# A change to a kernel

A Trainium2 kernel in raw Bass. Each change is traced through the code before it is run; then its result is given, and at the end why.

## The inputs

From the reference program:

~~~python
D_MODEL = 1024
BATCH = 1
SEQ = 512
DEPTH = 2
N_META = 16
NORM_EPS = 1e-6
SSM_D_INNER = 2 * D_MODEL
SSM_HEAD_DIM = 64
SSM_HEADS = SSM_D_INNER // SSM_HEAD_DIM
SSM_GROUPS = 4
SSM_HEADS_PER_GROUP = SSM_HEADS // SSM_GROUPS
SSM_STATE = 128
SSM_CONV = 4
SSM_CHUNK = 256
SSM_CONV_DIM = SSM_D_INNER + 2 * SSM_GROUPS * SSM_STATE
SSM_IN_DIM = SSM_D_INNER + SSM_CONV_DIM + SSM_HEADS
SB_HEAD_DIM = 64
SB_HEADS = D_MODEL // SB_HEAD_DIM
SB_WIDTH = SB_HEADS * SB_HEAD_DIM
SB_Q_BLOCK = 128
D_FF = 256 * ((8 * D_MODEL // 3 + 255) // 256)
FFN_CONV = 3
CHUNK = 64
LEFT_CHUNKS = 8
BAND = LEFT_CHUNKS + 1
ATTN_HEAD_DIM = 64
ATTN_HEADS = D_MODEL // ATTN_HEAD_DIM
MAX_REL = 256
DN_HEAD_DIM = 128
DN_HEADS = D_MODEL // DN_HEAD_DIM
DN_WIDTH = DN_HEADS * DN_HEAD_DIM
CONV_K = 4
D_FF_2 = 4 * D_MODEL
EPS = 1e-6
N_MIXERS = 2
N_ATTN_LAYERS = (DEPTH + 1) // 2
N_DN_LAYERS = DEPTH // 2
_drawn_inputs = setup_inputs
def setup_inputs(seed=0):
    out = dict(first_inputs(seed))
    for name, value in second_inputs(seed + 1).items():
        if name != "x":
            out[name + "_2"] = value
    return out
def setup_inputs(seed=0):
    import zlib
    import numpy as np
    out = dict(_drawn_inputs(seed))
    spreads = {}
    factors = {'kv_norm': 4.79,
     'sb_norm': 8.0,
     'ffn_norm': 2.884,
     'ffn_conv_b': 2.796,
     'attn_norm_2': 8.0,
     'attn_rel_bias_2': 4.111,
     'dn_norm_2': 3.619,
     'dn_head_norm_2': 6.276,
     'mlp_norm_2': 3.118,
     'final_norm_2': 2.872}
    for name, (base, spread) in spreads.items():
        noise = np.random.default_rng([zlib.crc32(name.encode()), seed]).standard_normal(out[name].shape)
        drawn = base * np.exp(spread * noise) if base else spread * noise
        out[name] = jnp.asarray(drawn.astype(out[name].dtype))
    for name, factor in factors.items():
        out[name] = (out[name] * factor).astype(out[name].dtype)
    return out
~~~

## The kernel

This version passes the check below. Parts that the changes do not touch are left out, as marked.

~~~python
from contextlib import ExitStack
import concourse.bass as bass
from concourse import mybir
F32 = mybir.dt.float32
F32R = mybir.dt.float32r
ACT = mybir.ActivationFunctionType
ALU = mybir.AluOpType
AX = mybir.AxisListType.X
P = 128
D = 1024
KT = D // P
META = 16
SEQ = 512
LA = META + SEQ
EPS = 1e-6
SSM_IN = 2048
GROUPS = 4
SSM_HEADS = 32
HPG = SSM_HEADS // GROUPS
# ... lines 20 to 65 left out
LBLK = [(128 * i, min(P, LA - 128 * i), LA - 128 * i) for i in range(5)]
# ... lines 67 to 71 left out
SBANK = [[(0, 0, 0, 416), (1, 400, 416, 112)], [(1, 0, 128, 400)], [(2, 0, 256, 272)],
         [(2, 272, 384, 144)], [(2, 416, 512, 16)]]
def build_program(nc, slabs, params, x_in, rel_in, consts_in, out):
    ctx = ExitStack()
    with ctx:
        sems = {}
        def S(name):
            if name not in sems:
                sems[name] = ctx.enter_context(nc.semaphore(name))
            return sems[name]
# ... lines 82 to 94 left out
        xl, _ = place("x_lo", [P, KT, LA], F32R)
        A_SIZE = 2 * KT * LA * 4
# ... lines 97 to 101 left out
        X, X0 = place("mix_x", [P, 16, LA])
        B, B0 = place("mix_b", [P, 5, D])
        z_t = sb("z_t", XT, LA, at=M0)
        bc_t = sb("bc_t", 8, LA, at=B0)
# ... lines 106 to 112 left out
        sqb, SQB_AT = place("sqb", [P, LA])
# ... lines 114 to 117 left out
        ident = cst[:, 0:P]
# ... lines 119 to 125 left out
        t1, T1_AT = place("t1", [P, 2, LA])
        t2, T2_AT = place("t2", [P, 2, LA])
        C0 = cursor[0]
        C_SIZE = nc.sbuf_usable_end - C0
        ps = ctx.enter_context(nc.psum_tensor("ps", [P, 8, 512], F32))
        def scratch(prefix, start, size):
            at = [start]
            def take(name, *shape, dt=F32):
                at[0] = (at[0] + 31) // 32 * 32
                n = 4
                for s in shape:
                    n *= s
                at[0] += n
                assert at[0] <= start + size, (prefix, name, at[0] - start - size)
                return sb(prefix + name, *shape, dt=dt, at=at[0] - n)
# ... lines 141 to 157 left out
        def slab_hi(act, s, i=0):
            n = s + AHEAD
            act.wait_ge(S(f"w_loaded{n % RING}"), 16 * (n // RING + 1) + 16 * i)
            act.activation(w_high[:, n % RING, :], w_raw[:, n % RING, :], ACT.Copy).then_inc(S("w_hi"), 1)
        def slab_lo(dve, s, i=0):
            n = s + AHEAD
            dve.wait_ge(S("w_hi"), n + 1 + 4 * i)
            dve.tensor_tensor(w_low[:, n % RING, :], w_raw[:, n % RING, :],
                              w_high[:, n % RING, :].bitcast(F32), ALU.subtract).then_inc(S("w_lo"), 1)
# ... lines 167 to 180 left out
        def gemm(pe, name, hi, lo, T, blocks=KT, ready=None, between=None, norm=None):
            s0, t0, kgs = SLAB0[name], TILE0[name], KGS[name]
            def body(j, i):
                slot, kg = (s0 + j) % RING, j % kgs
                tslot = (t0 + j // kgs) % 2
                pe.wait_ge(S("w_lo"), s0 + j + 1 + 4 * i)
# ... lines 187 to 226 left out
        def gemm_lead(pe, name, hi, lo, k, ready, T):
            s0, t0 = SLAB0[name], TILE0[name]
# ... lines 229 to 234 left out
            for j in range(2):
                pe.wait_ge(S("w_lo"), s0 + j + 1)
# ... lines 237 to 240 left out
            for j in range(2, KT):
                pe.wait_ge(S("w_lo"), s0 + j + 1)
# ... lines 243 to 246 left out
        def take_scaled(dve, name, j, i, dst, T, scale=None):
            dve.wait_ge(S("slab_done"), SLAB0[name] + j + 1 + 4 * i)
            src = ps_tile((TILE0[name] + j) % 2, T)
# ... lines 250 to 254 left out
        def conv_taps(dve, name, j, i, width, wcol, conv0, T, skip=0):
            src, acc = pad[:, j % 2, :], cacc[:, j % 2, 0:T]
            off = 4 - width + skip
            dve.wait_ge(S("tile_taken"), taken(name, j, i))
            dve.tensor_scalar(acc, src[:, off:off + T], wcol(0), None, ALU.mult).then_inc(S("conv"), 1)
            for k in range(1, width):
                dve.wait_ge(S("conv"), conv0 + width * j + k + width * 4 * i)
                dve.scalar_tensor_tensor(acc, src[:, off + k:off + k + T], wcol(k), acc,
                                         ALU.mult, ALU.add).then_inc(S("conv"), 1)
# ... lines 264 to 272 left out
        def split_lo(dve, xi, kt, gain, T, gk=0):
            dve.wait_ge(S("x_hi"), KT * xi + kt + 1)
            dve.scalar_tensor_tensor(xl[:, kt, 0:T], hv(kt, T), gain_col(gain, gk + kt),
                                     xh[:, kt, 0:T].bitcast(F32), ALU.mult, ALU.subtract).then_inc(S("x_lo"), 1)
        def residual_dve(dve, name, T, split=None, join=False):
            s0, kgs = SLAB0[name], KGS[name]
            for u in range(KT):
# ... lines 280 to 283 left out
                dve.wait_ge(S("slab_done"), s0 + (u + 1) * kgs)
                dve.tensor_tensor(cut(hv(u, T), T), ps_tile((TILE0[name] + u) % 2, T), cut(hv(u, T), T),
                                  ALU.add).then_inc(S("tile_taken"), 1)
# ... lines 287 to 294 left out
        def join_square(act, u):
            if u >= 3:
                act.wait_ge(S("join_sum"), u - 2)
            dst = t1[:, 0, 0:SEQ] if u == 0 else cacc[:, u % 2, 0:SEQ]
            act.activation(dst, hv(u, SEQ), ACT.Square, scale=col("final_norm", u)).then_inc(S("join_sq"), 1)
        def join_add(dve, u):
# ... lines 301 to 303 left out
            dve.tensor_tensor(t1[:, 0, 0:SEQ], t1[:, 0, 0:SEQ], cacc[:, u % 2, 0:SEQ], ALU.add).then_inc(S("join_sum"), 1)
        def residual_act(act, name, T, n=None, split=None, join=False, first=0):
            s0, kgs = SLAB0[name], KGS[name]
            for u in range(KT):
# ... lines 308 to 317 left out
                elif n == 9:
# ... lines 319 to 324 left out
                    act.activation(hv(u, T), hv(u, T), ACT.Copy, scale=col("final_norm_2", u)).then_inc(S("y_gain"), 1)
        def square_of(kt):
            return sqa if kt == 0 else (sqb, rvar)[kt % 2]
        def square(act, n, kt, T):
# ... lines 329 to 333 left out
            act.activation(square_of(kt)[:, 0:T], hv(kt, T), ACT.Square).then_inc(S("squares"), 1)
        def stats_pool(pool, n, T):
            for kt in range(1, KT if n < 9 else KT - 1):
# ... lines 337 to 339 left out
                pool.tensor_tensor(sqa[:, 0:T], sqa[:, 0:T], square_of(kt)[:, 0:T], ALU.add).then_inc(S("sumsq"), 1)
# ... lines 341 to 370 left out
        def ffn_dve(dve, layer, n, split):
# ... lines 372 to 375 left out
            for r, k in enumerate(FFN_ROUNDS):
# ... lines 377 to 380 left out
                def hid_lo(q, i):
                    dve.wait_ge(S("mid_hi"), mid0 + q + 1 + 2 * i)
                    dve.tensor_tensor(tile_of(ml, q + 2 * i, TD), t1[:, q, 0:TD], tile_of(mh, q + 2 * i, TD).bitcast(F32),
                                      ALU.subtract).then_inc(S("mid_lo"), 1)
                def body(j, i):
# ... lines 386 to 393 left out
                    if j % 2:
                        dve.wait_ge(S("conv"), conv0 + 3 * (j + 1) + 12 * i)
                        dve.wait_ge(S("gate"), g0 + q + 1 + 2 * i)
                        dve.scalar_tensor_tensor(t1[:, q, 0:TD], cacc[:, 1, 0:TD], rcol("ffn_conv_b", tile, 4 * i),
                                                 t2[:, q, 0:TD], ALU.add, ALU.mult).then_inc(S("hidden"), 1)
# ... lines 399 to 405 left out
        def ffn_act(act, layer, n, n_next, split):
# ... lines 407 to 410 left out
            for r, k in enumerate(FFN_ROUNDS):
# ... lines 412 to 416 left out
                def body(j, i):
# ... lines 418 to 424 left out
                    else:
                        act.wait_ge(S("hidden"), g0 + q + 1 + 2 * i)
                        act.activation(tile_of(mh, q + 2 * i, TD), t1[:, q, 0:TD], ACT.Copy).then_inc(S("mid_hi"), 1)
# ... lines 428 to 435 left out
        def mlp_dve(dve, layer, n, split):
            stats_dve(dve, n)
            for r in range(MT // KT):
                name = f"mlp{layer}_up{r}"
                mid0, u0 = MID0[f"mlp{layer}"] + KT * r, 32 * layer + KT * r
                def hid_lo(j, i):
                    dve.wait_ge(S("mid_hi"), mid0 + j + 1 + 4 * i)
                    dve.wait_ge(S("squared"), u0 + j + 1 + 4 * i)
                    dve.tensor_tensor(ml[:, bass.ds(j + 4 * i, 1), 0:SEQ].rearrange("p a t -> p (a t)"),
                                      t2[:, j % 2, 0:SEQ],
                                      mh[:, bass.ds(j + 4 * i, 1), 0:SEQ].rearrange("p a t -> p (a t)").bitcast(F32),
                                      ALU.subtract).then_inc(S("mid_lo"), 1)
# ... lines 448 to 461 left out
        def mlp_act(act, layer, n, n_next, split):
            stats_act(act, n, SEQ)
            for r in range(MT // KT):
                name = f"mlp{layer}_up{r}"
                def body(j, i):
                    slab_hi(act, SLAB0[name] + j, i)
                    act.wait_ge(S("tile_taken"), taken(name, j, i))
                    act.activation(mh[:, bass.ds(j + 4 * i, 1), 0:SEQ].rearrange("p a t -> p (a t)"),
                                   t1[:, j % 2, 0:SEQ], ACT.Square).then_inc(S("mid_hi"), 1)
                steps(act, name, body)
                residual_act(act, f"mlp{layer}_down{r}", SEQ, n_next if r == 3 else None, split if r == 3 else None)
        def softplus_act(act, sem, base, x, bias, e, l):
# ... lines 474 to 477 left out
            act.activation(l, e, ACT.Ln, bias=1.0).then_inc(sem, 1)
        def softplus_dve(dve, sem, base, act_sem, act_val, x, bias, e, l, u, m, dst, first=1, last=9):
# ... lines 480 to 497 left out
        def scaled_stage_dve(dve, name, dst, T, scale=None):
# ... lines 499 to 510 left out
        def conv_stage_act(act, name, first, bname, conv0, T, dst):
            def body(j, i):
# ... lines 513 to 515 left out
                act.activation(dst(j + 4 * i), cacc[:, j % 2, 0:T], ACT.Silu, **kw).then_inc(S("conv_used"), 1)
# ... lines 517 to 519 left out
        def vtok_pe(pe, src, T, sem, base, first, bank=4):
# ... lines 521 to 530 left out
        def vtok_dve(dve, dst, T, first, bank=4):
            for i in range(-(-T // P)):
# ... lines 533 to 535 left out
                dve.tensor_copy(dst[0:n, i, :].rearrange("p (a n) -> p a n", a=2), ps[0:n, b:b + 2, :])\
                   .then_inc(S("vtok_taken"), 1)
        take = scratch("ssd_", PAD_AT, nc.sbuf_usable_end - PAD_AT)
        dec = take("decay", 4, SEQ)
        cbm = take("cb", 2, SEQ)
        gsq1 = take("gsq1", LA)
        take = scratch("ssdc_", C0, C_SIZE)
        a_two = take("a_two", LA, dt=F32R)
        sel_r = take("sel", P, dt=F32R)
        later_r = take("later", P, dt=F32R)
        dt_in = take("dt_in", LA)
        ext = sb("ssdc_ext", SSM_HEADS, META, at=C0 + (LA + 2 * P) * 4)
        take = scratch("ssda_", A0, A_SIZE)
        x_tok = take("x_tok", 2, 5, 512)
# ... lines 550 to 556 stand in the diff
        pick_r = take("pick", SSM_HEADS, dt=F32R)
        w_tok = take("w_tok", 3, SSM_HEADS)
        e_tot = take("e_tot", 2, SSM_HEADS)
        cbx = take("cb_ext", GROUPS, META)
        cbc = take("cb_corner", GROUPS, META)
        into = sb("ssd_into", 2, LA - P, at=CST_AT + 4 * 4 * P)
        corner = sb("ssd_corner", SSM_HEADS, META, at=RVAR_AT)
        gsq = [sqa, gsq1]
        dt_rows, a_rows = rvar, sqb
# ... lines 566 to 571 stand in the diff
        Y_BANK, E_BANK, PREP_BANK = 2, 6, 7
        CB, BT, X_T, U = 0, 1, 2, 7
        PREPS = 10
        FIRST_BANK = (4, 7, 0, 1, 2, 3, 7, 0, 1, 7)
        BEFORE_Y = {2: (BT,), 3: (X_T,), 4: (X_T + 2,), 5: (X_T + 3,), 6: (U + 1,), 7: (U + 2,)}
        AFTER_Y = {1: (CB,), 3: (X_T + 1,), 5: (X_T + 4, U)}
        FIRST_OUT = 16
        Z0, Z_T = SLAB0["z"], TILE0["z"]
        OUT_S, OUT_T = SLAB0["ssd_out0"], TILE0["ssd_out0"]
        def packed(i, t):
            return LOFF[i] + t - LBLK[i][0]
# ... lines 583 to 588 left out
        def prep_bank(g, k):
            return PREP_BANK if g else FIRST_BANK[k]
        def heads8(ap):
            return ap.rearrange("p (e d) -> p e d", e=HPG)
# ... lines 593 to 596 left out
        def ssd_pe(pe):
# ... lines 598 to 601 left out
                pe.wait_ge(S("w_lo"), Z0 + j + 1)
                pe.wait_ge(S("tile_taken"), Z_T + j + 1)
                blocks_pe(pe, Z0 + j, 2 * ((Z_T + j) % 2), xh, xl, 0, KT, 0, True, True).then_inc(S("slab_done"), 1)
            def rows_to_tokens():
                for g in range(GROUPS):
                    pe.matmul(ps[:, 6, 320 + META * g:336 + META * g], bc_t[:, g, 384:SEQ], bc_t[:, GROUPS + g, SEQ:LA],
                              start=True, stop=True)
                for g in range(GROUPS):
# ... lines 610 to 619 stand in the diff
            def bcast(hh):
                if hh >= 2:
                    pe.wait_ge(S("ssd_exp"), bc_no(hh - 2))
                b0, pick = bc_bank(hh), pick_r[:, hh:hh + 1].to_broadcast((P, P))
                pe.matmul(ps[:, b0, :], pick, a_two[:, 0:SEQ], start=True, stop=False, skip_group_check=True)
                mm = pe.matmul(ps[:, b0, :].rearrange("p (a t) -> p a t", a=4), sel_r[:],
                               later_r[:].rearrange("p (a t) -> p a t", a=1).to_broadcast((P, 4, P)),
                               start=False, stop=True, skip_group_check=True)
                mm.then_inc(S("ssd_bc"), 1)
            def bcast_pair(p):
                if p:
                    pe.wait_ge(S("ssd_exp"), into_no(p - 1))
                else:
                    pe.wait_ge(S("ssd_split"), 6)
                pe.matmul(ps[:, E_BANK, 0:LA - P], pick2[:, p % 2, :], a_two[:, P:LA], start=True, stop=True).then_inc(S("ssd_bc"), 1)
            def prep(g, k):
                b = prep_bank(g, k)
                if g:
                    pe.wait_ge(S("ssd_prep_taken"), PREPS * g + k)
                if k == CB:
                    for s0, n, _ in LBLK[:4]:
                        mm = pe.matmul(ps[:, b, s0:s0 + P], bc_t[:, g, s0:s0 + P], bc_t[:, GROUPS + g, s0:s0 + P],
                                       start=True, stop=True)
                elif k == BT:
                    for c in range(3):
                        mm = pe.transpose(ps[:, b, P * c:P * c + P], bc_t[:, g, P * c:P * c + P], ident[:])
                elif k < U:
                    s0, n, _ = LBLK[k - X_T]
                    for f in range(4):
                        mm = pe.transpose(ps[0:n, b, P * f:P * f + P], X[:, 4 * g + f, s0:s0 + n], ident[:])
                else:
                    c = k - U
                    pe.wait_ge(S("ssd_xw"), 3 * g + c + 1)
                    mm = pe.matmul(ps[:, b, :], bc_t[:, g, P * c:P * c + P], st_t[:, g % 2, c, :], start=True, stop=True)
                mm.then_inc(S("ssd_prep"), 1)
            def y_pair(p):
# ... lines 656 to 659 left out
                if p % 4 == 0:
                    pe.wait_ge(S("ssd_prep_taken"), PREPS * g + U)
# ... lines 662 to 672 left out
                if p % 4 == 0:
                    pe.wait_ge(S("ssd_prep_taken"), PREPS * (g + 1))
# ... lines 675 to 679 left out
            def group_sum(g, b0):
                pe.wait_ge(S("ssd_gsq"), 7 * (g + 1))
                for k, (c, m) in enumerate(halves(LA)):
                    mm = pe.matmul(ps[:, b0 + k, 0:m], ones[:, 0:P], gsq[g % 2][:, c:c + m], start=True, stop=True)
                mm.then_inc(S("ssd_gsum"), 1)
# ... lines 685 to 692 left out
            for j in range(XT):
# ... lines 694 to 696 left out
                if j == 11:
                    prep(0, CB)
                    pe.wait_ge(S("ssd_tok"), 2)
                    prep(0, BT)
                if j == 13:
                    pe.wait_ge(S("ssd_split"), 4)
                    pe.wait_ge(S("ssd_prep_taken"), CB + 1)
                    bcast(0)
                    bcast(1)
# ... lines 706 to 717 stand in the diff
                if hh + 2 < SSM_HEADS:
                    bcast(hh + 2)
                    if hh % 2 == 0:
                        bcast_pair(hh // 2 + 1)
                if g + 1 < GROUPS:
                    for k in BEFORE_Y.get(e, ()):
                        prep(g + 1, k)
                if hh >= FIRST_OUT:
# ... lines 726 to 737 left out
            for w in range(SSM_HEADS - FIRST_OUT, 4 * KT):
                if w == SSM_HEADS - FIRST_OUT:
                    pe.wait_ge(S("ssd_y_taken"), SSM_HEADS // 2)
# ... lines 741 to 743 left out
                if w == 20:
                    pe.wait_ge(S("ssd_exp"), 3 * SSM_HEADS // 2)
                    group_sum(GROUPS - 1, 4)
        def ssd_act(act):
            for kt in range(KT):
# ... lines 749 to 751 left out
                act.activation(first_square(kt), h[:, kt, :], ACT.Square).then_inc(S("squares"), 1)
# ... lines 753 to 764 left out
            def factors():
                act.wait_ge(S("ssd_tok"), 3)
# ... lines 767 to 769 left out
                act.activation(v, v, ACT.Exp).then_inc(S("ssd_split"), 1)
# ... lines 771 to 783 left out
            def decay_into(p):
# ... lines 785 to 787 left out
                if p >= 2:
                    act.wait_ge(S("ssd_gated"), 2 * (p - 2) + 1)
                act.activation(into[:, p % 2, :], ps[:, E_BANK, 0:LA - P], ACT.Exp).then_inc(S("ssd_exp"), 1)
            def group_factor(g, b0):
                act.wait_ge(S("ssd_gsum"), g + 1)
                if g:
                    act.wait_ge(S("ssd_grs"), g)
                    act.wait_ge(S("hg_full"), 4 * g)
                act.activation(cut(rstd[:], LA), ps[:, b0:b0 + 2, 0:264], ACT.Ln, scale=1.0 / 512, bias=eps_col[:])\
                   .then_inc(S("ssd_gln"), 1)
                act.wait_ge(S("ssd_gln"), g + 1)
                act.activation(rstd[:], rstd[:], ACT.Exp, scale=-0.5).then_inc(S("ssd_grs"), 1)
            def group_hi(g, f):
# ... lines 801 to 806 stand in the diff
                if j == 2:
                    act.preload_act_table_set("natural_log_exp_and_others")
                    softplus_act(act, sem, 0, dt_in[R2, :], col("ssd_dt_bias", 0, R2), row_e, row_l)
                    act.activation(nega[R2, :], col("ssd_a_log", 0, R2), ACT.Exp).then_inc(sem, 1)
                    for rows, k in ((R32, 0), (R_LO, SSM_HEADS), (R_NONE, 0)):
                        act.activation(pick_r[rows, :], ident[rows, k:k + SSM_HEADS], ACT.Copy)
# ... lines 813 to 827 stand in the diff
            for hh in range(SSM_HEADS):
                g, e = hh // HPG, hh % HPG
                if hh + 2 < SSM_HEADS:
# ... lines 831 to 836 stand in the diff
                    group_factor(g - 1, 0)
# ... lines 838 to 843 stand in the diff
                if w == 20:
                    group_factor(GROUPS - 1, 4)
                    for f in range(4):
                        group_hi(GROUPS - 1, f)
                if w >= 3 * KT:
                    split_hi(act, 1, 1, w - 3 * KT, "ffn_norm", LA, 0)
                    square(act, 1, w - 3 * KT, LA)
        def ssd_dve(dve):
# ... lines 852 to 862 left out
            def step_size(first, last):
                softplus_dve(dve, sem, 0, S("ssd_softplus"), 3, dt_in[R2, :], col("ssd_dt_bias", 0, R2), row_e, row_l,
                             row_u, row_m, dt_rows[R2, :], first, last)
            def decay_rows():
                dve.wait_ge(S("ssd_softplus"), 4)
                dve.tensor_scalar(nega[R2, :], nega[R2, :], -1.0, None, ALU.mult).then_inc(sem, 1)
                dve.wait_ge(sem, 10)
                dve.tensor_scalar(row_u, dt_rows[R2, :], nega[R2, :], None, ALU.mult).then_inc(sem, 1)
                dve.wait_ge(sem, 11)
                dve.wait_ge(S("sumsq"), 7)
                for t0, n in CHUNK:
                    op = dve.tensor_tensor_scan(a_rows[R2, t0:t0 + n], ones[R2, 0:n], row_u[:, t0:t0 + n], 0.0,
                                                ALU.mult, ALU.add)
# ... lines 876 to 881 stand in the diff
                for c in range(3):
                    dve.tensor_scalar(end_rows[:, c, :], head, a_rows[R32, P * c + P - 1:P * c + P], None, ALU.mult)
# ... lines 884 to 898 stand in the diff
                dve.wait_ge(S("ssd_tok"), 1)
                dve.tensor_tensor(w_tok[:].rearrange("p c h -> p (c h)"), ps[:, 6, 160:256],
                                  a_tok[:, 0:3, :].rearrange("p c h -> p (c h)"), ALU.subtract)
                for t, n, i in ((ext, P, 3), (corner, META, 4)):
                    dve.tensor_tensor(t[0:n, :, :], ps[0:n, 5, :].rearrange("p (h t) -> p h t", h=SSM_HEADS),
                                      a_tok[0:n, i, :].rearrange("p (h o) -> p h o", o=1)
                                      .to_broadcast((n, SSM_HEADS, META)), ALU.subtract)
                dve.tensor_scalar(a_neg[:], a_tok[:, 0:4, :], -1.0, None, ALU.mult).then_inc(S("ssd_tok"), 1)
                dve.wait_ge(S("ssd_tok"), 2)
                dve.tensor_tensor(corner[0:META, :, :], corner[0:META, :, :],
                                  later_r[0:META, 0:META].bitcast(F32).rearrange("p (o t) -> p o t", o=1)
                                  .to_broadcast((META, SSM_HEADS, META)), ALU.add).then_inc(S("ssd_tok"), 1)
            def corners():
                dve.wait_ge(S("ssd_split"), 5)
                for t, cb, n in ((ext, cbx, P), (corner, cbc, META)):
                    for g in range(GROUPS):
# ... lines 915 to 946 stand in the diff
                if hh % HPG == 0:
                    dve.wait_ge(S("ssd_prep_taken"), PREPS * g + CB + 1)
                d = dec[:, hh % 4, :]
                dve.tensor_tensor(d, d, cbm[:, g % 2, :], ALU.mult).then_inc(S("ssd_m"), 1)
            def take_y(p):
# ... lines 952 to 959 stand in the diff
                dve.wait_ge(S("ssd_y_taken"), p + 1)
                dve.tensor_tensor(X[:, p, P:LA], X[:, p, P:LA], into[:, p % 2, :], ALU.add).then_inc(S("ssd_gated"), 1)
            def gate_y(p):
                dve.wait_ge(S("ssd_gated"), 2 * p + 1)
                if p == 0:
                    dve.wait_ge(S("z_silu"), 16)
                dve.tensor_tensor(X[:, p, :], X[:, p, :], z_t[:, p, :], ALU.mult).then_inc(S("ssd_gated"), 1)
            def group_full(g, f):
                t = 4 * g + f
                dve.wait_ge(S("ssd_grs"), g + 1)
                dve.scalar_tensor_tensor(X[:, t, :], X[:, t, :], col("ssd_gate_norm", t), rstd[:], ALU.mult,
                                         ALU.mult).then_inc(S("hg_full"), 1)
            def group_lo(g, f):
                t = 4 * g + f
                dve.wait_ge(S("hg_hi"), t + 1)
                dve.tensor_tensor(hg_lo[:, t, :], X[:, t, :], hg_hi[:, t, :].bitcast(F32),
                                  ALU.subtract).then_inc(S("hg_lo"), 1)
            def add_out(w):
# ... lines 978 to 982 left out
                dve.tensor_tensor(cut(h[:, u, :], LA), ps[:, b:b + 2, 0:264], cut(h[:, u, :], LA),
                                  ALU.add).then_inc(S("tile_taken"), 1)
            lows_begin(dve, "z")
            for j in range(XT):
                slab_lo(dve, Z0 + j)
                take_scaled(dve, "z", j, 0, z_t[:, j, :], LA)
                if j in (3, 4, 5):
# ... lines 990 to 1008 stand in the diff
                if 1 <= hh < SSM_HEADS - 1:
                    weights(hh + 1)
                if hh % 2 == 0 and hh:
                    take_y(q)
# ... lines 1013 to 1021 stand in the diff
                    add_out(hh - FIRST_OUT)
                if hh % 2 == 0 and hh:
                    gate_y(q)
                if hh >= FIRST_OUT and (hh - FIRST_OUT) % 2 == 0:
                    slab_lo(dve, OUT_S + (hh - FIRST_OUT) // 2)
                if g and e in (4, 5):
                    for f in (2 * e - 8, 2 * e - 7):
                        group_full(g - 1, f)
# ... lines 1030 to 1038 stand in the diff
            last = GROUPS - 1
            for w in range(SSM_HEADS - FIRST_OUT, 4 * KT):
                if w % 2 == 0:
                    slab_lo(dve, OUT_S + w // 2)
                add_out(w)
                if w == 20:
                    group_full(last, 0)
                    group_full(last, 1)
                elif w == 21:
# ... lines 1048 to 1057 left out
        def ssd_pool(pool):
            for kt in range(1, KT):
# ... lines 1060 to 1062 left out
                pool.tensor_tensor(sqa[:], sqa[:], first_square(kt), ALU.add).then_inc(S("sumsq"), 1)
            pool.wait_ge(S("consts_loaded"), 16)
            lows_pool(pool, "bc")
            lows_pool(pool, "xs")
            def weigh(g, c):
                if g == 0 and c == 0:
                    pool.wait_ge(S("ssd_split"), 5)
                pool.wait_ge(S("ssd_prep_taken"), PREPS * g + X_T + c + 1)
                if g >= 2:
                    pool.wait_ge(S("ssd_y"), 4 * (g - 1))
# ... lines 1073 to 1101 stand in the diff
        sp_t = take("softplus", 2, LPK)
        sw_t = take("weights", 2, LPK)
        sp_lo = sb("sb_softplus_lo", 2, LPK, dt=F32R, at=PAD_AT)
        sp_hi0 = sb("sb_softplus_hi0", LBLK[0][2], dt=F32R, at=SQB_AT)
        sp_hi1 = sb("sb_softplus_hi1", LOFF[4] - LOFF[1], dt=F32R, at=CST_AT + 4 * 4 * P)
        tri_r = sb("sb_tri", P, dt=F32R, at=SQA_AT + 4 * LBLK[1][2])
        SP_SPLIT = ((sp_hi1[:, LOFF[2] - LOFF[1]:LOFF[4] - LOFF[1]], LOFF[2], LOFF[4], 0),
                    (sp_hi1[:, 0:LOFF[2] - LOFF[1]], LOFF[1], LOFF[2], 1),
                    (sp_hi0[:, 416:LOFF[1]], 416, LOFF[1], 1),
                    (sp_hi0[:, 0:416], 0, 416, 2))
        run_t = {1: sb("sb_run1", LBLK[1][2], at=SQA_AT), 2: sb("sb_run2", LBLK[2][2], at=RVAR_AT),
                 3: sb("sb_run3", LBLK[3][2], at=RVAR_AT + 4 * LBLK[2][2])}
# ... lines 1114 to 1139 left out
        def sb_pe(pe):
# ... lines 1141 to 1169 left out
            def logits(hh):
# ... lines 1171 to 1177 left out
                def block(i, piece, start):
                    s0, n, _ = LBLK[i]
                    bk, c, t, m = SBANK[i][piece]
# ... lines 1181 to 1193 left out
            def subtract_sums(hh):
                b0 = sb_base(hh)
                for k, (_, pieces, _, _) in enumerate(SB_PARTS):
# ... lines 1197 to 1199 left out
                    for i, bk, c, t, m in pieces:
# ... lines 1201 to 1210 left out
                        if i < 4:
                            sj, nj, _ = LBLK[i + 1]
# ... lines 1213 to 1217 left out
            def values(hh):
                po, b0 = 64 * (hh % 2), sb_base(hh)
                pe.wait_ge(S("sb_min"), 3 * hh + 3)
                for k, (blocks, _, _, _) in enumerate(SB_PARTS):
                    pe.wait_ge(S("sb_w"), 3 * hh + k + 1)
                    for i in blocks:
                        s0, n, _ = LBLK[i]
# ... lines 1225 to 1270 left out
        def sb_act(act):
            stats_act(act, 2, LA)
            for j in range(KT):
# ... lines 1274 to 1278 left out
                act.activation(mh[:, j, :], h[:, j, :], ACT.Copy, scale=col("sb_norm", j)).then_inc(S("x_hi"), 1)
# ... lines 1280 to 1282 left out
            def softplus_parts(hh):
# ... lines 1284 to 1293 left out
                act.activation(w[0:META, LOFF[4]:LPK], w[0:META, LOFF[4]:LPK], ACT.Exp, scale=-1.0).then_inc(S("sb_e"), 1)
# ... lines 1295 to 1321 left out
            act.activation(tri_r[:], neg_tri, ACT.Copy).then_inc(S("sb_tri"), 1)
# ... lines 1323 to 1337 left out
        def sb_dve(dve):
            stats_dve(dve, 2)
            for j in range(KT):
# ... lines 1341 to 1343 left out
                dve.scalar_tensor_tensor(ml[:, j, :], h[:, j, :], col("sb_norm", j), mh[:, j, :].bitcast(F32),
                                         ALU.mult, ALU.subtract).then_inc(S("x_lo"), 1)
# ... lines 1346 to 1353 left out
            def take_vt(f):
# ... lines 1355 to 1357 left out
                dve.tensor_copy(B[0:META, 4, P * f:P * f + P], ps[0:META, b + 1, 0:P]).then_inc(S("tile_taken"), 1)
# ... lines 1359 to 1391 left out
            def add_out(r, u, bank):
# ... lines 1393 to 1397 left out
                dve.tensor_tensor(cut(hv(u, LT_IN), LT_IN), ps[:, bank:bank + 2, 0:LT_IN // 2], cut(hv(u, LT_IN), LT_IN),
                                  ALU.add).then_inc(S("tile_taken"), 1)
# ... lines 1400 to 1437 left out
        def sb_pool(pool):
# ... lines 1439 to 1447 left out
            def running_sums(hh):
                if hh:
                    pool.wait_ge(S("sb_sums"), 3 * hh)
                for k, (blocks, _, _, _) in enumerate(SB_PARTS):
# ... lines 1452 to 1458 left out
                    for i in blocks:
                        if i in run_t:
# ... lines 1461 to 1467 left out
                            pool.tensor_tensor(sums[:, P:nl], own[:, P:nl], earlier, ALU.add).then_inc(S("sb_run"), 1)
# ... lines 1469 to 1474 left out
        def join_pe(pe):
# ... lines 1476 to 1478 left out
            pe.matmul(ps[:, 5, :], ones[:, 0:P], t1[:, 0, 0:SEQ], start=True, stop=True).then_inc(S("stat_ready"), 1)
        def join_dve(dve):
            v = rvar[:, 0:SEQ]
            dve.wait_ge(S("stat_ready"), 5)
            dve.tensor_scalar(v, ps[:, 4, :], EPS / D, EPS * EPS, ALU.mult, ALU.add).then_inc(S("join_var"), 1)
            dve.wait_ge(S("join_var"), 1)
            dve.scalar_tensor_tensor(v, ps[:, 5, :], 1.0 / D, v, ALU.mult, ALU.add).then_inc(S("join_var"), 1)
            stats_dve(dve, 4)
        def join_act(act):
# ... lines 1488 to 1490 left out
            act.activation(v, v, ACT.Ln).then_inc(S("stat_ln"), 1)
# ... lines 1492 to 1494 left out
            act.activation(v, ps[:, 4, :], ACT.Ln, scale=1.0 / D, bias=eps_col[:]).then_inc(S("join_ln"), 1)
# ... lines 1496 to 1502 left out
        take = scratch("rel_", PAD_AT, nc.sbuf_usable_end - PAD_AT)
# ... lines 1504 to 1514 left out
        T_AT = [(3, 0), (4, 0), (5, 0), (4, 384)]
# ... lines 1516 to 1530 left out
        def rel_pe(pe):
# ... lines 1532 to 1566 left out
            def transposes(hh):
# ... lines 1568 to 1572 left out
                for j in range(4):
                    bk, c = T_AT[j]
# ... lines 1575 to 1636 left out
        def rel_act(act):
# ... lines 1638 to 1647 left out
            def take_t(hh):
# ... lines 1649 to 1651 left out
                act.activation(probT[:, hh % 2, 0:512], ps[:, 3, :], ACT.Copy).then_inc(S("rel_ta"), 1)
            def out_hi(p):
                act.wait_ge(S("rel_values"), p + 1)
                act.activation(mh[:, p, 0:SEQ], ps[:, O_BANK, :], ACT.Copy).then_inc(S("rel_o_hi"), 1)
# ... lines 1656 to 1673 left out
        def rel_dve(dve):
            slab_lo(dve, SR)
            join_dve(dve)
            def take_unit(n):
                f, kind = n // 3, n % 3
                dve.wait_ge(S("slab_done"), SR + n + 1)
                src = ps[:, unit_bank(n), :]
# ... lines 1681 to 1725 left out
            def out_lo(p):
                dve.wait_ge(S("rel_o_hi"), p + 1)
                dve.tensor_tensor(ml[:, p, 0:SEQ], ps[:, O_BANK, :], mh[:, p, 0:SEQ].bitcast(F32),
                                  ALU.subtract).then_inc(S("rel_o"), 1)
            def add_out(r, u):
# ... lines 1731 to 1736 left out
                dve.tensor_tensor(hv(u, SEQ), ps[:, bank, :], hv(u, SEQ), ALU.add).then_inc(S("tile_taken"), 1)
# ... lines 1738 to 1790 left out
        take = scratch("dn_", A0, A_SIZE)
# ... lines 1792 to 1821 left out
        def l2_square(act, u):
# ... lines 1823 to 1825 left out
            act.activation(l2_buf[u], X[:, l2_tile(u), 0:SEQ], ACT.Square).then_inc(S("l2_sq"), 1)
# ... lines 1827 to 1968 left out
        def dn_act(act):
# ... lines 1970 to 1981 left out
            def l2_factors(g):
                for u in range(4 * g, 4 * g + 4):
                    act.wait_ge(S("l2_sum"), u + 1)
                    act.activation(l2_buf[u % NL2], ps[:, 4 + u % 4, :], ACT.Ln, bias=eps_col[:]).then_inc(S("l2_ln"), 1)
# ... lines 1986 to 2015 left out
            def out_squares(pr):
                for z in range(2):
                    act.wait_ge(S("dn_sp"), 8 * pr + 6 + z + 1)
                    act.activation(osq[z][:, 0:SEQ], ps[:, 4 * z + 2, :], ACT.Square).then_inc(S("dn_osq"), 1)
# ... lines 2020 to 2027 left out
            def out_hi(pr):
                for z in range(2):
                    hh = 2 * pr + z
                    act.wait_ge(S("dn_ofull"), 2 * hh + 2)
                    act.activation(mh[:, hh, 0:SEQ], zd_t[:, hh, 0:SEQ], ACT.Copy).then_inc(S("dn_o_hi"), 1)
            for pr in range(DH // 2):
# ... lines 2034 to 2042 left out
                for z, hh, b0, w in both:
                    act.activation(w[QG][:].rearrange("p a b -> p (a b)"), ps[:, b0, :], ACT.Exp).then_inc(S("dn_egc"), 1)
                    act.activation(glast[z][:], ps[:, b0, P - 1:SEQ:P], ACT.Copy).then_inc(S("dn_glast"), 1)
# ... lines 2046 to 2054 left out
                for k in range(1, 7):
                    for z, hh, b0, w in both:
                        if k == 1:
                            act.wait_ge(S("dn_pm"), hh + 1)
                        for q in range(2):
                            act.wait_ge(S("dn_pw"), 28 * pr + 4 * k + 2 * z + q + 1)
                            act.activation(half(w[DM], q), bank_half(b0, q), ACT.Copy).then_inc(S("dn_w"), 1)
# ... lines 2062 to 2082 left out
        def dn_dve(dve):
# ... lines 2084 to 2093 left out
            def decay_rows():
# ... lines 2095 to 2100 left out
                for c in range(CH):
                    dve.tensor_tensor_scan(g_rows[R8, P * c:P * c + P], ones[R8, 0:P], row_buf[3][:, P * c:P * c + P], 0.0,
                                           ALU.mult, ALU.add).then_inc(S("dn_scan"), 1)
# ... lines 2104 to 2109 left out
            def take_tokens(dst, i, n, bank, step):
                dve.wait_ge(S("vtok_ready"), n + 1)
                dve.tensor_copy(dst[:, i, 0:SEQ], ps[:, bank, :])
                dve.tensor_copy(dst[:, i, SEQ:2 * SEQ], ps[:, bank + step, :]).then_inc(S("vtok_taken"), 1)
# ... lines 2114 to 2150 left out
            def out_lo(pr):
                for z in range(2):
                    hh = 2 * pr + z
                    dve.wait_ge(S("dn_o_hi"), hh + 1)
                    dve.tensor_tensor(ml[:, hh, 0:SEQ], zd_t[:, hh, 0:SEQ], mh[:, hh, 0:SEQ].bitcast(F32),
                                      ALU.subtract).then_inc(S("dn_o"), 1)
# ... lines 2157 to 2295 left out
        def _(sp):
# ... lines 2297 to 2358 left out
        def _(pool):
# ... lines 2360 to 2362 left out
        def _(act):
# ... lines 2364 to 2370 left out
        def _(dve):
# ... lines 2372 to 2382 left out
        def _(pe):
# ... lines 2384 to 2473 left out
~~~

## The check

Each version is built for the chip and then run in the instruction-level simulator with its race detector on. The run must end, and the outputs must be finite and agree with the reference within bounds. A version can fail by a data race, a semaphore race, a deadlock, NaN or inf, wrong values, a read of memory that it has not written, or a refusal by the build. The simulator fills memory that was never written with NaN and refuses most reads of bytes that still belong to an earlier tile.

## Change 1, to the kernel above

~~~diff
--- before.py
+++ after.py
@@ -550,7 +550,6 @@
         st_t = take("state", 2, 3, 512)
         pick2 = take("pick2", 2, P, dt=F32R)
         take = scratch("ssdb_", B0 + 8 * LA * 4, 5 * D * 4 - 8 * LA * 4)
-        dt_tok = take("dt_tok", 5, SSM_HEADS)
         a_tok = take("a_tok", 5, SSM_HEADS)
         a_neg = take("a_neg", 4, SSM_HEADS)
         nega = take("nega", 1)
@@ -566,6 +565,7 @@
         R32, R2 = slice(0, SSM_HEADS), slice(0, 2 * SSM_HEADS)
         R_LO, R_NONE = slice(SSM_HEADS, 2 * SSM_HEADS), slice(2 * SSM_HEADS, P)
         row_e, row_l, row_u, row_m = t1[R2, 0, :], t1[R2, 1, :], t2[R2, 0, :], t2[R2, 1, :]
+        ln_rows, source_rows = t1[R32, 1, :], t1[R32, 0, :]
         last_rows = t2[R32, 0, 0:SEQ].rearrange("p (h t) -> p h t", h=SSM_HEADS)
         end_rows = t2[R32, 1, 0:3 * SSM_HEADS].rearrange("p (c h) -> p c h", c=3)
         CHUNK = ((0, P), (P, P), (2 * P, P), (3 * P, P + META))
@@ -610,10 +610,9 @@
                     pe.matmul(ps[0:META, 6, 384 + META * g:400 + META * g], bc_t[:, g, SEQ:LA],
                               bc_t[:, GROUPS + g, SEQ:LA], start=True, stop=True)
                 pe.wait_ge(S("ssd_scan"), 2)
+                pe.wait_ge(S("ssd_split"), 4)
                 for i, (s0, n, _) in enumerate(LBLK):
-                    pe.transpose(ps[0:n, 6, 32 * i:32 * i + 32], dt_rows[R32, s0:s0 + n], ident[R32, R32])
-                for i, (s0, n, _) in enumerate(LBLK):
-                    pe.transpose(ps[0:n, 7, 32 * i:32 * i + 32], a_rows[R32, s0:s0 + n], ident[R32, R32])
+                    pe.transpose(ps[0:n, 7, 32 * i:32 * i + 32], source_rows[:, s0:s0 + n], ident[R32, R32])
                 pe.matmul(ps[:, 6, 160:256], ones[R32, 0:P], end_rows.rearrange("p c h -> p (c h)"), start=True, stop=True)
                 mm = pe.matmul(ps[:, 5, :], ones[R32, 0:P], last_rows.rearrange("p h t -> p (h t)"), start=True, stop=True)
                 mm.then_inc(S("ssd_rows_t"), 1)
@@ -706,12 +705,13 @@
             pe.wait_ge(S("tile_taken"), tiles_out("z"))
             for k in range(4):
                 prep(0, X_T + k)
-            bcast_pair(0)
             pe.wait_ge(S("ssd_prep_taken"), BT + 1)
             prep(0, X_T + 4)
             pe.wait_ge(S("ssd_prep_taken"), X_T + 5)
-            for c in range(3):
-                prep(0, U + c)
+            prep(0, U)
+            bcast_pair(0)
+            prep(0, U + 1)
+            prep(0, U + 2)
             slot_taken = (S("ssd_prep_taken"), PREPS)
             for hh in range(SSM_HEADS):
                 g, e = hh // HPG, hh % HPG
@@ -801,6 +801,27 @@
                 t = 4 * g + f
                 act.wait_ge(S("hg_full"), t + 1)
                 act.activation(hg_hi[:, t, :], X[:, t, :], ACT.Copy).then_inc(S("hg_hi"), 1)
+            def take_prep(g, k):
+                b = prep_bank(g, k)
+                act.wait_ge(S("ssd_prep"), PREPS * g + k + 1)
+                if k == CB:
+                    dst, src = cbm[:, g % 2, :], ps[:, b, :]
+                elif k == BT:
+                    dst, src = bc_t[:, g, 0:3 * P], ps[:, b, 0:3 * P]
+                elif k < U:
+                    n = LBLK[k - X_T][1]
+                    dst, src = x_tok[0:n, g % 2, k - X_T, :], ps[0:n, b, :]
+                else:
+                    dst, src = st_t[:, g % 2, 0, :], ps[:, b, :]
+                act.activation(dst, src, ACT.Copy).then_inc(S("ssd_prep_taken"), 1)
+            def square_y(g, f):
+                t = 4 * g + f
+                act.wait_ge(S("ssd_gated"), 2 * t + 2)
+                if f == 0 and g >= 2:
+                    act.wait_ge(S("ssd_gsum"), g - 1)
+                if f:
+                    act.wait_ge(S("ssd_gsq"), 7 * g + 2 * f - 1)
+                act.activation(sqb[:] if f else gsq[g % 2][:], X[:, t, :], ACT.Square).then_inc(S("ssd_gsq"), 1)
             for j in range(XT):
                 if j:
                     slab_hi(act, Z0 + j)
@@ -813,15 +834,22 @@
                     act.activation(sel_r[:], ident, ACT.Copy).then_inc(S("ssd_split"), 1)
                 if j == 7:
                     act.wait_ge(S("ssd_scan"), 1)
-                    act.activation(a_two[R2, :], a_rows[R2, :], ACT.Copy).then_inc(S("ssd_split"), 1)
+                    act.activation(a_two[R2, :], a_rows[R2, :], ACT.Copy)
+                    act.preload_act_table_set("natural_log_exp_and_others")
+                    act.wait_ge(S("ssd_split"), 2)
+                    act.activation(ln_rows, ln_rows, ACT.Ln).then_inc(S("ssd_split"), 1)
                 if j < 12:
                     z_gate(j)
             act.preload_act_table_set("natural_log_exp_and_others")
             factors()
+            take_prep(0, CB)
+            take_prep(0, BT)
             decay(0)
             decay(1)
             for j in range(12, XT):
                 z_gate(j)
+            for k in range(X_T, U + 1):
+                take_prep(0, k)
             pick_pair(0).then_inc(S("ssd_split"), 1)
             act.preload_act_table_set("natural_log_exp_and_others")
             decay_into(0)
@@ -831,6 +859,12 @@
                     decay(hh + 2)
                     if hh % 2 == 0:
                         decay_into(hh // 2 + 1)
+                if hh % 2 and hh > 1:
+                    square_y((hh // 2 - 1) // 4, (hh // 2 - 1) % 4)
+                if g + 1 < GROUPS:
+                    for k in BEFORE_Y.get(e, ()):
+                        if k <= U:
+                            take_prep(g + 1, k)
                 if hh >= FIRST_OUT and (hh - FIRST_OUT) % 2 == 0:
                     slab_hi(act, OUT_S + (hh - FIRST_OUT) // 2)
                 if g and e == 3:
@@ -838,6 +872,10 @@
                 if g and e in (4, 5):
                     for f in (2 * e - 8, 2 * e - 7):
                         group_hi(g - 1, f)
+                if g + 1 < GROUPS:
+                    for k in AFTER_Y.get(e, ()):
+                        take_prep(g + 1, k)
+            square_y(GROUPS - 1, 3)
             for w in range(SSM_HEADS - FIRST_OUT, 4 * KT):
                 if w % 2 == 0:
                     slab_hi(act, OUT_S + w // 2)
@@ -876,6 +914,7 @@
                 op.then_inc(S("ssd_scan"), 1)
                 dve.tensor_scalar(a_two[R_NONE, :], ones[R_NONE, 0:1].to_broadcast((P - 2 * SSM_HEADS, LA)), 0.0, None,
                                   ALU.mult)
+                dve.tensor_scalar(ln_rows, dt_rows[R32, :], 1e-37, None, ALU.max)
                 dve.tensor_scalar(later_r[:], causal, 1.0, BIG, ALU.subtract, ALU.mult).then_inc(S("ssd_split"), 1)
                 dve.wait_ge(S("ssd_scan"), 1)
                 head = ident[R32, R32]
@@ -884,15 +923,15 @@
                 dve.tensor_tensor(last_rows, head.rearrange("p (h o) -> p h o", o=1).to_broadcast((SSM_HEADS, SSM_HEADS, META)),
                                   a_rows[R32, SEQ:LA].rearrange("p (o t) -> p o t", o=1)
                                   .to_broadcast((SSM_HEADS, SSM_HEADS, META)), ALU.mult).then_inc(S("ssd_scan"), 1)
-            def tokens():
+            def source():
                 dve.wait_ge(S("ssd_split"), 3)
+                dve.tensor_tensor(source_rows, a_rows[R32, :], ln_rows, ALU.subtract)
                 dve.tensor_tensor(a_two[R_LO, :], a_rows[R_LO, :], a_two[R_LO, :].bitcast(F32), ALU.subtract)\
                    .then_inc(S("ssd_split"), 1)
+            def tokens():
                 dve.wait_ge(S("ssd_rows_t"), 1)
-                for t, bk in ((dt_tok, 6), (a_tok, 7)):
-                    dve.tensor_copy(t[:, 0:4, :].rearrange("p a b -> p (a b)"), ps[:, bk, 0:128])
-                    op = dve.tensor_copy(t[0:META, 4, :], ps[0:META, bk, 128:160])
-                op.then_inc(S("ssd_tok"), 1)
+                dve.tensor_copy(a_tok[:, 0:4, :].rearrange("p a b -> p (a b)"), ps[:, 7, 0:128])
+                dve.tensor_copy(a_tok[0:META, 4, :], ps[0:META, 7, 128:160]).then_inc(S("ssd_tok"), 1)
                 dve.tensor_copy(cbx[:].rearrange("p g t -> p (g t)"), ps[:, 6, 320:384])
                 dve.tensor_copy(cbc[0:META, :, :].rearrange("p g t -> p (g t)"), ps[0:META, 6, 384:448])
                 dve.tensor_copy(e_tot[:].rearrange("p c h -> p (c h)"), ps[:, 6, 192:256])
@@ -915,32 +954,16 @@
                         v = t[0:n, HPG * g:HPG * g + HPG, :]
                         dve.tensor_tensor(v, v, cb[0:n, g, :].rearrange("p (o t) -> p o t", o=1)
                                           .to_broadcast((n, HPG, META)), ALU.mult)
-            def take_prep(g, k):
-                b = prep_bank(g, k)
-                dve.wait_ge(S("ssd_prep"), PREPS * g + k + 1)
-                if k == CB:
-                    op = dve.tensor_copy(cbm[:, g % 2, :], ps[:, b, :])
-                elif k == BT:
-                    op = dve.tensor_copy(bc_t[:, g, 0:3 * P], ps[:, b, 0:3 * P])
-                elif k < U:
-                    i = k - X_T
-                    n = LBLK[i][1]
-                    op = dve.tensor_tensor(heads8(x_tok[0:n, g % 2, i, :]), heads8(ps[0:n, b, :]),
-                                           dt_tok[0:n, i, HPG * g:HPG * g + HPG].rearrange("p (e o) -> p e o", o=1)
-                                           .to_broadcast((n, HPG, 64)), ALU.mult)
-                elif k == U:
-                    op = dve.tensor_copy(st_t[:, g % 2, 0, :], ps[:, b, :])
-                else:
-                    c = k - U
-                    if g == 0 and c == 1:
-                        dve.wait_ge(S("ssd_split"), 5)
-                    dve.wait_ge(S("ssd_prep_taken"), PREPS * g + k)
-                    dve.tensor_tensor(heads8(st_t[:, g % 2, c, :]), heads8(st_t[:, g % 2, c - 1, :]),
-                                      e_tot[:, c - 1, HPG * g:HPG * g + HPG].rearrange("p (e o) -> p e o", o=1)
-                                      .to_broadcast((P, HPG, 64)), ALU.mult).then_inc(S("ssd_carried"), 1)
-                    dve.wait_ge(S("ssd_carried"), 2 * g + c)
-                    op = dve.tensor_tensor(st_t[:, g % 2, c, :], st_t[:, g % 2, c, :], ps[:, b, :], ALU.add)
-                op.then_inc(S("ssd_prep_taken"), 1)
+            def carry(g, c):
+                b, k = prep_bank(g, U + c), PREPS * g + U + c
+                dve.wait_ge(S("ssd_prep"), k + 1)
+                dve.wait_ge(S("ssd_prep_taken"), k)
+                dve.tensor_tensor(heads8(st_t[:, g % 2, c, :]), heads8(st_t[:, g % 2, c - 1, :]),
+                                  e_tot[:, c - 1, HPG * g:HPG * g + HPG].rearrange("p (e o) -> p e o", o=1)
+                                  .to_broadcast((P, HPG, 64)), ALU.mult).then_inc(S("ssd_carried"), 1)
+                dve.wait_ge(S("ssd_carried"), 2 * g + c)
+                dve.tensor_tensor(st_t[:, g % 2, c, :], st_t[:, g % 2, c, :], ps[:, b, :], ALU.add)\
+                   .then_inc(S("ssd_prep_taken"), 1)
             def weights(hh):
                 g = hh // HPG
                 dve.wait_ge(S("ssd_exp"), bc_no(hh))
@@ -952,8 +975,8 @@
                 dve.wait_ge(S("ssd_y"), p + 1)
                 dve.wait_ge(S("ssd_exp"), into_no(p))
                 skip = col("ssd_d_skip", p)
-                dve.scalar_tensor_tensor(X[:, p, 0:SEQ], X[:, p, 0:SEQ], skip, ps[:, Y_BANK, :], ALU.mult, ALU.add)
-                dve.scalar_tensor_tensor(X[:, p, SEQ:LA], X[:, p, SEQ:LA], skip, ps[:, Y_BANK + 1, 0:META], ALU.mult, ALU.add)
+                y = ps[:, Y_BANK:Y_BANK + 2, :].rearrange("p a n -> p (a n)")
+                dve.scalar_tensor_tensor(X[:, p, :], X[:, p, :], skip, y[:, 0:LA], ALU.mult, ALU.add)
                 dve.tensor_tensor(into[:, p % 2, :], ps[:, Y_BANK + 1, META:META + LA - P], into[:, p % 2, :], ALU.mult)\
                    .then_inc(S("ssd_y_taken"), 1)
             def add_into(p):
@@ -990,19 +1013,16 @@
                     step_size(*((1, 4), (5, 5), (6, 9))[j - 3])
                 if j == 6:
                     decay_rows()
+                if j == 8:
+                    source()
                 if j == 10:
                     tokens()
-                if j == 12:
-                    take_prep(0, CB)
-                    take_prep(0, BT)
                 if j == 14:
                     corners()
                     weights(0)
                     weights(1)
-            for k in range(5):
-                take_prep(0, X_T + k)
-            for c in range(3):
-                take_prep(0, U + c)
+            for c in (1, 2):
+                carry(0, c)
             for hh in range(SSM_HEADS):
                 g, e = hh // HPG, hh % HPG
                 q = hh // 2 - 1
@@ -1013,9 +1033,8 @@
                 if g and e == 6:
                     group_lo(g - 1, 2)
                     group_lo(g - 1, 3)
-                if g + 1 < GROUPS:
-                    for k in BEFORE_Y.get(e, ()):
-                        take_prep(g + 1, k)
+                if g + 1 < GROUPS and e in (6, 7):
+                    carry(g + 1, e - 5)
                 if hh % 2 == 0 and hh:
                     add_into(q)
                 if hh >= FIRST_OUT:
@@ -1030,9 +1049,6 @@
                 if g and e == 5:
                     group_lo(g - 1, 0)
                     group_lo(g - 1, 1)
-                if g + 1 < GROUPS:
-                    for k in AFTER_Y.get(e, ()):
-                        take_prep(g + 1, k)
             take_y(SSM_HEADS // 2 - 1)
             add_into(SSM_HEADS // 2 - 1)
             gate_y(SSM_HEADS // 2 - 1)
@@ -1073,29 +1089,18 @@
                 pool.tensor_tensor(heads8(st_t[:, g % 2, c, :]), heads8(x_tok[:, g % 2, c, :]),
                                    w_tok[:, c, HPG * g:HPG * g + HPG].rearrange("p (e o) -> p e o", o=1)
                                    .to_broadcast((P, HPG, 64)), ALU.mult).then_inc(S("ssd_xw"), 1)
-            def square_y(g, f):
-                acc, t, c = gsq[g % 2], 4 * g + f, 7 * g + 2 * f - 1
-                pool.wait_ge(S("ssd_gated"), 2 * t + 2)
-                if f == 0:
-                    if g >= 2:
-                        pool.wait_ge(S("ssd_gsum"), g - 1)
-                    pool.tensor_tensor(acc[:], X[:, t, :], X[:, t, :], ALU.mult).then_inc(S("ssd_gsq"), 1)
-                    return
-                pool.wait_ge(S("ssd_gsq"), c)
-                pool.tensor_tensor(sqb[:], X[:, t, :], X[:, t, :], ALU.mult).then_inc(S("ssd_gsq"), 1)
-                pool.wait_ge(S("ssd_gsq"), c + 1)
-                pool.tensor_tensor(acc[:], acc[:], sqb[:], ALU.add).then_inc(S("ssd_gsq"), 1)
+            def add_square(g, f):
+                pool.wait_ge(S("ssd_gsq"), 7 * g + 2 * f)
+                pool.tensor_tensor(gsq[g % 2][:], gsq[g % 2][:], sqb[:], ALU.add).then_inc(S("ssd_gsq"), 1)
             for c in range(3):
                 weigh(0, c)
             for g in range(GROUPS):
                 more = g + 1 < GROUPS
-                square_y(g, 0)
                 if more:
                     for c in range(3):
                         weigh(g + 1, c)
-                square_y(g, 1)
-                square_y(g, 2)
-                square_y(g, 3)
+                for f in (1, 2, 3):
+                    add_square(g, f)
             pool.wait_ge(S("ssd_gsum"), GROUPS)
             stats_pool(pool, 1, LA)
         take = scratch("sb_", PAD_AT, nc.sbuf_usable_end - PAD_AT)
~~~

### Trace

1. Hunks in order.
- dt_tok (5×32 fp32) is dropped, so a_tok and later tiles move down by 640 bytes.
- New views: ln_rows = t1[R32,1], source_rows = t1[R32,0]. These are the first 32 rows of row_l and row_e.
- rows_to_tokens: adds a wait on ssd_split≥4, drops the dt transposes to bank 6, and transposes source_rows into bank 7.
- PE prologue: bcast_pair(0) moves behind prep(0,U).
- ScalarE gains take_prep and square_y, an Ln at j==7, and new call sites.
- VectorE: ln_rows max, source(), shorter tokens(), carry in place of take_prep, take_y merged, new call sites.
- Pool: square_y becomes add_square.

2. Algebra. The decay was exp(a_t − a_s) times dt_s in x_tok. Now source = a_s − ln dt_s, so exp(a_t − source_s) = exp(a_t − a_s)·dt_s. a_tok holds source for every user: w_tok = end − a_tok, ext and corner likewise, and a_neg = −a_tok as bias. Each carries dt once, and x_tok becomes a raw copy. The carry uses e_tot, a copy of ps[6,192:256], which is total decay without dt. `into` uses a_two, also without dt. The state c=0 path goes through w_tok. Consistent.

3. Does the ln input hold? `tensor_scalar(ln_rows, dt_rows, 1e-37, None, ALU.max)` gives at least 1e-37, a normal fp32, and ln is about −85. A padded or zero dt then gives exp(−85) times the decay, which is negligible. Finite.

4. ssd_split count. Old increments: j==2-ish `sel_r` (1), later_r on VectorE, a_two on ScalarE at j==7, a_two low (4), factors' Exp (5), pick_pair (6). Now: sel_r and later_r make 2, the Ln makes 3, source's R_LO subtract makes 4. ScalarE waits `ssd_split ≥ 2` before Ln; that needs sel_r and later_r, and later_r follows the ln_rows max on VectorE. Completion of later_r stands for the max, as VectorE instructions run in a strict FIFO. The a_two copy, without its own increment, precedes the Ln in ScalarE's FIFO. Only 3 is now on the Ln; source waits 3. Good.

5. Is the write of ln_rows ordered after softplus's reads of row_l? row_l is read by softplus_dve on VectorE, whose last op yields dt_rows; decay_rows waits sem 10 and 11, past step 9. ScalarE's Ln writer of row_l precedes softplus_dve by ssd_softplus 3. source_rows over row_e: softplus reads row_e on VectorE before. `dt_rows` for the max: row_u at sem≥10 already needed the step-9 result. Closed by `dve.wait_ge(sem, 10)`.

6. Does source() read settled data? It waits ssd_split≥3, covering ScalarE's a_two copy and Ln. a_rows came from the scan, ssd_scan 1, waited by `dve.wait_ge(S("ssd_scan"), 1)` in decay_rows. source_rows is written without an increment, then the R_LO subtract increments split to 4, both on VectorE; PE waits split≥4, so the transposes see it. The j order: source at DVE j=8, tokens at 10. The call place of rows_to_tokens in PE's loop is in left-out lines.

7. Could that new wait deadlock? PE waits at rows_to_tokens for split 4. DVE j=8 take_scaled of z waits slab_done for slab 8, so PE must have issued slab 8 before. If rows_to_tokens stood before z slab 8 in PE order, PE would wait on source, which DVE reaches only after take_scaled("z",7) plus j=8's own take_scaled, executed ahead of the `if j == 8` block; that needs slab 8. The previous tokens() at j==10 both did split 4 and waited ssd_rows_t, with decay_rows at j=6 giving ssd_scan 2. So the old position lay anywhere after slab 6 and no later than slab 11. `prep(0, CB)` at j==11 stands in print, as does j==13; lines 694 to 696 are hidden. Source being moved out from j 10 to 8 with a split wait on PE suggests placement after slab 8, but this is not visible. ScalarE at j=7 waits ssd_scan 1 and split 2, both from DVE j=6, and slab_hi(Z0+7) precedes it with AHEAD. Not decidable further.

8. bank 7's other user: FIRST_BANK[1]=7 for BT, prep(0,BT) waits ssd_tok≥2, after tokens copies. Unchanged. Bank 6: end_rows and cb products unaffected; bcast_pair(0) writes bank 6 columns 0–399 and waits split≥6.

9. ScalarE and PE prologue cycle check. PE: CB at j 11, BT after ssd_tok 2, bcast(0/1) at 13 after prep_taken≥1. ScalarE: after j<12 gates, factors waits ssd_tok 3 (DVE j=10), take_prep CB, BT, then decay(0), decay(1). ScalarE's slab_hi runs for every j from 1 inside the loop `for j in range(XT)`, so PE is not starved. z_gate(j<12) needs DVE's take. DVE j=14: corners waits split 5 (factors), weights wait exp. weights(0) also waits prep_taken≥1. Fine. DVE j=14,15 then completes z, tile_taken reached. PE: waits tiles_out, X_T..X_T+3 into banks 0..3, waits BT+1=2, X_T+4 in bank 7, waits prep_taken≥7, prep(0,U) in bank 0. ScalarE takes X_T..U, where U needs PE's xw wait: Pool weigh(0,0) waits split 5 and prep_taken≥3. Then pick_pair increments split 6 and PE bcast_pair(0) proceeds. That is why it moved behind prep(0,U): before it, ScalarE would need prep U while PE waited for split 6. Now no cycle. prep U+1, U+2 wait ssd_xw 2, 3.

10. Bank reuse there: FIRST_BANK = (4,7,0,1,2,3,7,0,1,7). U in bank 0 and U+1 in bank 1 after prep_taken≥7 covers X_T, X_T+1. U+2 in bank 7, X_T+4 taken at 7. decay broadcasts use bc_bank, defined in left-out lines; bank 4 CB is unchanged.

11. ssd_prep_taken across two engines. In group 0, ScalarE gives counts 1–8, VectorE 9 and 10: carry(0,1) waits prep_taken≥8 and carry(0,2) waits ≥9. The next group's first increment is ScalarE's AFTER_Y[1] CB at hh=1. Can it fire before VectorE's 9th or 10th? take_prep(1,CB) waits `ssd_prep ≥ 11`; PE's prep(1,0) waits `prep_taken ≥ 10`. So ordered through PE. Group g≥1: every prep waits prep_taken≥10g+k before issue, which serializes all. Closed.

12. Main loop order, group g+1: PE order by e: AFTER 1 CB; BEFORE 2 BT; 3 X_T, after 3 X_T+1; 4 X_T+2; 5 X_T+3, after 5 X_T+4, U; 6 U+1; 7 U+2. ScalarE matches with k≤U; VectorE carries at e=6 (c=1) and e=7 (c=2). `prep(g+1,U)` waits ssd_xw from Pool. Pool runs weigh(g+1,0..2), then add_square(g,1..3). weigh(g+1,c) waits X_T+c+1 taken; with g≥1 it waits ssd_y 4g, old. Pool's xw for g+1 precedes add_square(g,·).

13. Does square_y on ScalarE stall? square_y(g,f≥2) waits ssd_gsq≥7g+2f−1, which for f=2 is 7g+3, needing add_square(g,1), behind weigh(g+1,2) on Pool. weigh(g+1,2) needs X_T+2 of group g+1 taken. ScalarE at odd hh: p=hh//2−1. hh=3 → p=0 (f0), 5 → f1, 7 → f2, 9 → f3. At hh=7 (e=7), X_T+2 was taken at e=4. weigh done. add_square(0,1) waits gsq 2: f0 and f1 done. Good. At f=1, wait 7g+1: met by f0. f0 of group 1 is p=4, hh=11; count 7 must hold for the group-0 sum; does f0 of g=1 increment gsq to 8 before add_square(0,3) made it 7? square_y(0,3) gives 6 at hh=9, add_square(0,3) gives 7 on Pool. square_y(1,0) at hh=11 waits only ssd_gated 10 and, for g<2, nothing on gsq.

14. Consequence: semaphore ssd_gsq has two incrementing engines at that point: Pool's seventh, and ScalarE's f0 of the next group. PE's group_sum waits `ssd_gsq ≥ 7(g+1)`. With count 6, either ScalarE's f0 of group 1 or Pool's add can make 7. Formerly both sat in Pool's queue, in order. Does another line order them? Between square_y(0,3) at hh=9 and square_y(1,0) at hh=11, ScalarE runs at e=3 (hh=11) `group_factor(g-1, 0)`, which waits ssd_gsum 1, and that follows PE's group_sum and its gsq≥7. But in the loop, square_y is printed ahead of `if g and e == 3`, so group_factor comes after the f0 of hh=11. ssd_gated≥10 comes from VectorE gate_y(4) at hh=10 and does not name Pool's add or group_sum. PE's wait of group_sum sits in hidden lines around y; VectorE's gate_y at hh 10 depends on ssd_y 5, and if PE issues group_sum(0) before y_pair(4), the gsq≥7 wait would precede. Is that possible? group_sum(0) needs square_y(0,3), ssd_gated 8 from gate_y(3) at DVE hh=8; y_pair(4) is issued around hh 9. group_factor at e=3 with b0=0 points to group_sum at about e=2 or 3, possibly after y_pair(4), in an unseen line.

15. Other order sources: square_y(1,0) writes gsq1, disjoint from gsq[0], so no data race. sqb: square_y(g,1) waits 7g+1; for g=1 that is 8, which is 7 adds plus f0, so add_square(0,3) is complete before sqb is overwritten. But the f=0 write alone is free. For g≥2 f0 waits gsum g−1: that orders group g−2's sum, not group g−1's add.

16. take_y merged: y spans two banks 2 and 3, contiguous as 1024 columns, taking 0:528; one PSUM input, legal. carry reads bank b with one PSUM operand. ScalarE's x_tok writes fp32 to SBUF. square_y writes rows of gsq; gsq1 full LA.

17. Weighing. Numbers are right, the prologue order is deliberate and cycle-free as printed. The chief exposure is ssd_gsq: at 6, two engines can raise it, and PE's wait for 7 may be met by the wrong increment unless a hidden group_sum place forces order via ssd_gated. No printed line orders Pool's add_square(g,3) before ScalarE's square_y(g+1,0). The detector is expected to report this as a semaphore race. Second risk is the hidden place of rows_to_tokens.

Verdict before the run: it fails with a semaphore race (chance of passing: 35 in 100).

### Result

The version failed with a semaphore race.

~~~text
SemaphoreRace: PE (I-13134) waits for semaphore $127 ssd_gsq >= 7, which can be met by Pool (I-644) (incremented it to 7) and also by Activation (I-2054) (incremented it to 8): on hardware the wait may pass after either.
~~~

## Trying a fix

Step 14 found this fault. PE's `group_sum(0)` waits for `ssd_gsq` 7, which Pool's `add_square(0, 3)` supplies, while Activation's `square_y(1, 0)` gives the increment seen as 8 without waiting for Pool. That square has to wait for 7 * g; the same gap stands at groups 2 and 3.

~~~diff
--- before.py
+++ after.py
@@ -820,6 +820,6 @@
                 if f == 0 and g >= 2:
                     act.wait_ge(S("ssd_gsum"), g - 1)
-                if f:
-                    act.wait_ge(S("ssd_gsq"), 7 * g + 2 * f - 1)
+                if g or f:
+                    act.wait_ge(S("ssd_gsq"), 7 * g + max(2 * f - 1, 0))
                 act.activation(sqb[:] if f else gsq[g % 2][:], X[:, t, :], ACT.Square).then_inc(S("ssd_gsq"), 1)
             for j in range(XT):
~~~

Groups 1 to 3 now start their first square after counts 7, 14 and 21, so every uncounted increment follows the counted ones. No cycle appears: Pool's last add needs the square at hh=9, 17 or 25, and the new wait stands at hh=11, 19 or 27. Counts and space stay unchanged. The remaining risk is a second fault hidden by this one, in left-out waits or in the moved `take_prep` and Ln. Chance of passing: 82 in 100.

The patched version passed the check.

The run confirms that the `ssd_gsq` wait closes the race and that the new wait makes no deadlock; the patched version was not run on a chip. It cures the fault and keeps the whole change. It gives up one overlap: the first square of groups 1 to 3 can no longer run beside Pool's last add of the group before. The three groups share one line, and no run tested a single group's wait alone.

## Why change 1 failed

The rule that decides the case is that of a wait for at least a count: an increment which the wait did not count, but which could meet it in place of one that it counted, is safe only when it is ordered after the wait, or after the increments that the wait counted. The first square of the next group was ordered after neither. Before the change Pool issued the last add and that square in one queue.

A chip could be harmed: were ScalarE's increment first, PE could read `gsq[0]` before Pool's last add finishes and form a wrong norm. That wrong order was not run.

The trace in hindsight. Steps 13 and 14 decided it: they count 6 after the fourth square and find the printed `group_factor` too late to order the next one.

Step 15 is false in "7 adds plus f0": group 0's seven are four squares and three adds. Its bound of 8 stands.

Step 14's "about e=2 or 3" for `group_sum` was a guess from left-out lines. The failing run settles that no hidden line ordered the two increments. Step 7's placement of `rows_to_tokens` also rested on left-out lines; the patched version keeps it and ends its run, so the deadlock doubt is closed in the simulator.

To carry over. When some increments of a counted semaphore move from one engine to another, check that the first increment of the next round is still ordered after the wait on the round before, or after the increments which that wait counts, because the single queue that ordered them is gone.
